# A change to a kernel

A Trainium2 kernel in Tile. Each change is traced through the code before it is run; then its result is given, and at the end why.

## The inputs

From the reference program:

~~~python
D_MODEL = 1024
BATCH = 1
SEQ = 256
DEPTH = 2
N_BRANCH = 4
BRANCH_W = D_MODEL // 4
POOL_WINDOWS = (2, 4, 8, 16)
POOL_GW = BRANCH_W // len(POOL_WINDOWS)
CONV_W = 3
DA_HEADS = 4
DA_HEAD_DIM = BRANCH_W // (2 * DA_HEADS)
DA_V_DIM = 2 * DA_HEAD_DIM
ROPE_THETA = 10000.0
Q_BLOCK = 128
SG_CHUNK = 128
SG_GROUPS = 4
SG_GW = BRANCH_W // SG_GROUPS
N_GROUPS = 4
EXPERTS_PER_GROUP = 4
N_EXPERTS = N_GROUPS * EXPERTS_PER_GROUP
TOP_K = 2
EXPERT_HIDDEN = 256
IN_COLS = BRANCH_W + 3 * BRANCH_W + 3 * BRANCH_W + 2 * BRANCH_W + N_BRANCH * D_MODEL
LN_EPS = 1e-5
NEG_INF = -1e30
DEEPNORM_ALPHA = (2 * DEPTH) ** 0.25
DEEPNORM_BETA = (8 * DEPTH) ** -0.25
kernel_name = 'hybrid_gated_pool_conv_diffattn_sgmlp_hmoe'
_drawn_inputs = setup_inputs
def setup_inputs(seed: int = 0) -> dict:
    key = jax.random.key(seed)
    ks = jax.random.split(key, 32)
    f32 = jnp.float32
    L = DEPTH
    def nrm(k, shape, scale):
        return jax.random.normal(k, shape, f32) * scale
    return {
        'x': nrm(ks[0], (BATCH, SEQ, D_MODEL), 1.0),
        'w_in': nrm(ks[1], (L, D_MODEL, IN_COLS), D_MODEL ** -0.5),
        'pool_w': nrm(ks[2], (L, len(POOL_WINDOWS), POOL_GW, POOL_GW), POOL_GW ** -0.5),
        'pool_scale': 1.0 + nrm(ks[3], (L, BRANCH_W), 0.02),
        'conv_w': nrm(ks[4], (L, CONV_W, BRANCH_W), CONV_W ** -0.5),
        'lam_q1': nrm(ks[5], (L, DA_HEAD_DIM), 0.1),
        'lam_k1': nrm(ks[6], (L, DA_HEAD_DIM), 0.1),
        'lam_q2': nrm(ks[7], (L, DA_HEAD_DIM), 0.1),
        'lam_k2': nrm(ks[8], (L, DA_HEAD_DIM), 0.1),
        'subln_g': 1.0 + nrm(ks[9], (L, DA_V_DIM), 0.02),
        'sg_ln_g': 1.0 + nrm(ks[10], (L, BRANCH_W), 0.02),
        'sg_ln_b': nrm(ks[11], (L, BRANCH_W), 0.02),
        'sg_w': nrm(ks[12], (L, SG_GROUPS, SG_CHUNK, SG_CHUNK), SG_CHUNK ** -0.5),
        'sg_b': 1.0 + nrm(ks[13], (L, SG_GROUPS, SG_CHUNK), 0.02),
        'w_branch': nrm(ks[14], (L, N_BRANCH, BRANCH_W, D_MODEL), BRANCH_W ** -0.5),
        'w_o': nrm(ks[15], (L, D_MODEL, D_MODEL), D_MODEL ** -0.5 * DEEPNORM_BETA),
        'ln1_g': 1.0 + nrm(ks[16], (L, D_MODEL), 0.02),
        'ln1_b': nrm(ks[17], (L, D_MODEL), 0.02),
        'w_rg': nrm(ks[18], (L, D_MODEL, N_GROUPS), D_MODEL ** -0.5),
        'b_rg': nrm(ks[19], (L, N_GROUPS), 0.01),
        'w_re': nrm(ks[20], (L, N_GROUPS, D_MODEL, EXPERTS_PER_GROUP), D_MODEL ** -0.5),
        'b_re': nrm(ks[21], (L, N_GROUPS, EXPERTS_PER_GROUP), 0.01),
        'w_gate': nrm(ks[22], (L, N_EXPERTS, D_MODEL, EXPERT_HIDDEN), D_MODEL ** -0.5),
        'w_up': nrm(ks[23], (L, N_EXPERTS, D_MODEL, EXPERT_HIDDEN), D_MODEL ** -0.5),
        'w_down': nrm(ks[24], (L, N_EXPERTS, EXPERT_HIDDEN, D_MODEL), EXPERT_HIDDEN ** -0.5 * DEEPNORM_BETA),
        'ln2_g': 1.0 + nrm(ks[25], (L, D_MODEL), 0.02),
        'ln2_b': nrm(ks[26], (L, D_MODEL), 0.02),
    }
def setup_inputs(seed=0):
    import zlib
    import numpy as np
    out = dict(_drawn_inputs(seed))
    spreads = {}
    factors = {'pool_scale': 8.0,
     'lam_q1': 3.562,
     'lam_k1': 3.184,
     'lam_q2': 3.397,
     'lam_k2': 6.155,
     'subln_g': 7.321,
     'sg_ln_g': 31.405,
     'sg_ln_b': 29.984,
     'sg_b': 21.436,
     'b_rg': 6.313,
     'b_re': 25.624}
    for name, (base, spread) in spreads.items():
        noise = np.random.default_rng([zlib.crc32(name.encode()), seed]).standard_normal(out[name].shape)
        drawn = base * np.exp(spread * noise) if base else spread * noise
        out[name] = __import__('jax').numpy.asarray(drawn.astype(out[name].dtype))
    for name, factor in factors.items():
        out[name] = (out[name] * factor).astype(out[name].dtype)
    return out
~~~

## The kernel

This version passes the check below. Parts that the changes do not touch are left out, as marked.

~~~python
import math
from contextlib import ExitStack, nullcontext
import numpy as np
import concourse.bass as bass
import concourse.tile as tile
from concourse import mybir
from concourse._compat import with_exitstack
F32 = mybir.dt.float32
F32R = mybir.dt.float32r
BF16 = mybir.dt.bfloat16
I32 = mybir.dt.int32
AF = mybir.ActivationFunctionType
OP = mybir.AluOpType
AX = mybir.AxisListType
L = 2
S = 256
D = 1024
P = 128
KD = D // P
ALPHA = (2 * L) ** 0.25
EPS = 1e-5
NU = 81
SCALE = 32 ** -0.5
RAW = 4
SPL = 8
CAP = 64
MORE = 32
NE = 16
NP = NE // 2
CYCLE = RAW + SPL
FIRST = CYCLE + 3
WARM = 10
FIRST_E = 33
C_COS, C_SIN, C_RC, C_IOTA, C_ODD, C_ID, C_REV, C_15 = 0, 256, 512, 544, 800, 802, 930, 934
C_N = 950
W_PS, W_CW, W_SB, W_R, W_WS, W_PW, W_G1, W_B1 = 0, 2, 8, 12, 172, 684, 940, 948
W_N = 956
B_SUB, B_SG, B_SBB, B_R, B_LAM = 0, 256, 512, 768, 788
B_N = 916
def unit_names():
    n = [("p", c) for c in ("u", "vv", "v", "q", "k", "pool", "gb", "gc", "h")]
    for half in range(2):
        for bi, br in enumerate((0, 1, 3, 2)):
            n += [("t", br, half, 0), ("t", br, half, 1)]
            if bi % 2 == 0:
                n.append(("b", br, {0: 1, 3: 2}[br], half))
    n += [("o", kh, half) for kh in range(2) for half in range(2)]
    n += [("g", e, kh) if kh < 2 else ("d", e) for e in range(NE) for kh in range(3)]
    return n
@with_exitstack
def trunk(ctx: ExitStack, tc: tile.TileContext, x, xT, wu, rows, brow, lnp, cst, ut, out):
    nc = tc.nc
    V, A, G, T = nc.vector, nc.scalar, nc.gpsimd, nc.tensor
    dp = ctx.enter_context(tc.tile_pool(name="dp", bufs=1, space=bass.MemoryType.DRAM))
    x2d = dp.tile([P, 2, D], F32, name="x2d")
    cp = ctx.enter_context(tc.tile_pool(name="cp", bufs=1))
    raw_p = ctx.enter_context(tc.tile_pool(name="raw", bufs=RAW))
    sp_p = ctx.enter_context(tc.tile_pool(name="sp", bufs=SPL))
    mp = ctx.enter_context(tc.tile_pool(name="mp", bufs=1))
    big = ctx.enter_context(tc.tile_pool(name="big", bufs=1))
    sm = ctx.enter_context(tc.tile_pool(name="sm", bufs=2))
    ps_mm = ctx.enter_context(tc.tile_pool(name="ps_mm", bufs=4, space=bass.MemoryType.PSUM))
    ps_dn = ctx.enter_context(tc.tile_pool(name="ps_dn", bufs=2, space=bass.MemoryType.PSUM))
    ps_sm = ctx.enter_context(tc.tile_pool(name="ps_sm", bufs=2, space=bass.MemoryType.PSUM))
    uid = [0]
    def nm(s):
        uid[0] += 1
        return f"{s}{uid[0]}"
    def f32(ap):
        return ap.bitcast(F32)
    def split(src, hi, lo, eng=V):
        A.copy(hi, src)
        eng.tensor_tensor(lo, src, f32(hi), op=OP.subtract)
    def psum():
        return ps_mm.tile([P, 512], F32, tag="mm", name=nm("mm"))
    def psumd():
        return ps_dn.tile([P, 512], F32, tag="dn", name=nm("dn"))
    def psum2():
        return [psumd(), psumd()]
    def psums():
        return ps_sm.tile([P, 512], F32, tag="sm", name=nm("ps"))
    class Unit:
        def __init__(self, l, i, pieces=1, raw=None):
            self.raw = raw if raw is not None else raw_p.tile([P, 2048], F32, tag="raw", name=nm("raw"))
            for q in range(pieces):
                c = slice(q * 2048 // pieces, (q + 1) * 2048 // pieces)
                self.load = nc.sync.dma_start(self.raw[:, c], wu[l * NU + i][:, c])
            self.parts = {}
            self.pool = (0, 1) if l > 0 and i < 3 else (1,) if 3 <= i < 9 else ()
        def quarter(self, q):
            if q % 2 == 0:
                hl = sp_p.tile([P, 2, 1024], F32R, tag="sp", name=nm("sp"))
                self.parts[q // 2] = (hl[:, 0], hl[:, 1])
            c = slice(q % 2 * 512, q % 2 * 512 + 512)
            split(self.raw[:, q * 512:(q + 1) * 512], *(h[:, c] for h in self.parts[q // 2]))
        def half(self, q, eng=None):
            if q not in self.parts:
                eng = eng or (G if q in self.pool else V)
                hl = sp_p.tile([P, 2, 1024], F32R, tag="sp", name=nm("sp"))
                hi, lo = hl[:, 0], hl[:, 1]
                split(self.raw[:, q * 1024:(q + 1) * 1024], hi, lo, eng)
                self.parts[q] = (hi, lo)
            return self.parts[q]
        def views(self, q, k):
            w = 1024 // k
            hi, lo = self.half(q)
            return [(hi[:, i * w:(i + 1) * w], lo[:, i * w:(i + 1) * w]) for i in range(k)]
    def begin():
        xr = raw_p.tile([P, 2048], F32, tag="raw", name=nm("xr"))
        thi = big.tile([P, KD, S], F32R, tag="thi", name=nm("thi"))
        tlo = big.tile([P, KD, S], F32R, tag="tlo", name=nm("tlo"))
# ... lines 112 to 120 left out
    warm = mp.tile([P, 512], BF16, tag="T16b", name="warm")
# ... lines 122 to 127 left out
    cs = cp.tile([P, C_N], F32, name="cs")
    utb = cp.tile([P, 2, P], BF16, name="utb")
# ... lines 130 to 132 left out
    oneb = cp.tile([P, P], BF16, name="oneb")
    G.memset(oneb, 1.0)
    onef = cp.tile([P, P], F32, name="onef")
# ... lines 136 to 144 left out
    identb = cp.tile([P, P], BF16, name="identb")
    G.tensor_copy(identb, ident)
    maskb = utb[:, 1, :]
    idr = cp.tile([P, P], F32R, name="idr")
    G.tensor_copy(idr, ident)
    def rstd_of(var, n, tag):
        v = sm.tile([P, n], F32, tag=tag + "v", name=nm("v"))
        V.tensor_scalar(v, var, EPS, None, op0=OP.add)
        y = sm.tile([P, n], F32, tag=tag + "y", name=nm("y"))
        V.tensor_scalar(y.bitcast(I32), v.bitcast(I32), -0.5, 1597463007.0, op0=OP.mult, op1=OP.add)
        hv = sm.tile([P, n], F32, tag=tag + "hv", name=nm("hv"))
        V.tensor_scalar(hv, v, -0.5, None, op0=OP.mult)
        for _ in range(3):
            a = sm.tile([P, n], F32, tag=tag + "a", name=nm("a"))
# ... lines 159 to 163 left out
            y2 = sm.tile([P, n], F32, tag=tag + "y2", name=nm("y2"))
# ... lines 165 to 167 left out
    def three(ps, pairs, first=True, last=True):
        n = len(pairs) * 3
        i = 0
        for ah, al, bh, bl in pairs:
            for a, b in ((ah, bh), (al, bh), (ah, bl)):
                T.matmul(ps, a, b, start=(first and i == 0), stop=(last and i == n - 1))
                i += 1
    def stats(src, tag, w):
        st = sm.tile([P, len(src), 6], F32, tag=tag + "st", name=nm("st"))
        for i, s_ in enumerate(src):
            V.bn_stats(st[:, i, :], s_)
        mv = sm.tile([P, 2], F32, tag=tag + "mv", name=nm("mv"))
        V.bn_aggr(mv, st)
        return mv, rstd_of(mv[:, 1:2], 1, tag)
    def manual():
        return tc.manual_schedule(engines={mybir.EngineType.PE, mybir.EngineType.Activation, mybir.EngineType.DVE})
    HS = [slice(0, 512), slice(512, 1024)]
    def load_norm(l, i):
        r = []
        for j in range(2):
            r.append(mp.tile([P, D], F32, tag="gate", bufs=2, name=nm("lnp")))
            nc.sync.dma_start(r[j], lnp[l, i + j].partition_broadcast(P))
        return r
    def tr4(src, t, half, ks=range(4)):
        tp = psums()
        for k in ks:
            T.transpose(tp[:, k * P:(k + 1) * P], src[:, t, (half * 4 + k) * P:(half * 4 + k + 1) * P], ident)
        return tp.rearrange("p (k c) -> p k c", k=4)[:, ks[0]:ks[-1] + 1, :]
    def row_to_channels(src, dst, t, half, ks=range(4)):
        A.copy(dst[:, half * 4 + ks[0]:half * 4 + ks[-1] + 1, t * P:(t + 1) * P], tr4(src, t, half, ks))
    def row_to_parts(src, hi, lo, t, half):
        d = (slice(None), slice(half * 4, half * 4 + 4), slice(t * P, (t + 1) * P))
        split(tr4(src, t, half), hi[d], lo[d])
    class Norm:
        def __init__(self, st, mv=None):
            t_ = lambda s_, w=1: sm.tile([P, w], F32, tag="ln" + s_, name=nm("n" + s_))
            self.mv = mv
            if mv is None:
                self.mv = t_("mv", 2)
                V.bn_aggr(self.mv, st)
            self.v, self.y, self.hv, self.nmu, self.a = t_("v"), t_("y"), t_("hv"), t_("nmu"), t_("a")
            V.tensor_scalar(self.v, self.mv[:, 1:2], EPS, None, op0=OP.add)
            V.tensor_scalar(self.y.bitcast(I32), self.v.bitcast(I32), -0.5, 1597463007.0, op0=OP.mult, op1=OP.add)
            V.tensor_scalar(self.hv, self.v, -0.5, None, op0=OP.mult)
            if mv is None:
                V.tensor_scalar(self.nmu, self.mv[:, 0:1], -1.0, None, op0=OP.mult)
        def newton(self):
            V.scalar_tensor_tensor(self.a, self.y, self.hv[:, 0:1], self.y, op0=OP.mult, op1=OP.mult)
            V.scalar_tensor_tensor(self.y, self.a, 1.5, self.y, op0=OP.add, op1=OP.mult)
        def all(self):
            for _ in range(3):
                self.newton()
        def offset(self):
            self.nmr = sm.tile([P, 1], F32, tag="lnnmr", name=nm("nmr"))
            V.tensor_tensor(self.nmr, self.nmu, self.y, op=OP.mult)
        def scale(self, xs, g, src):
            return V.scalar_tensor_tensor(xs, src, self.mv[:, 0:1], g, op0=OP.subtract, op1=OP.mult)
        def shift(self, xs, b):
            return V.scalar_tensor_tensor(xs, xs, self.y[:, 0:1], b, op0=OP.mult, op1=OP.add)
    class Router:
        def __init__(self, nrm, sw, lg, t):
            self.nrm, self.sw, self.lg, self.t = nrm, sw, lg, t
        def new(self, s_, shape, dt=F32):
            return sm.tile([P] + shape, dt, tag="r" + s_, name=nm("r" + s_))
# ... lines 232 to 267 left out
        def both(self):
            self.sel = self.new("sel", [16], BF16)
            V.tensor_tensor(self.sel, *(s_.rearrange("p g e -> p (g e)") for s_ in self.sels), op=OP.add)
        def slot(self, rk):
            self.s16 = self.new("s16", [16])
            V.scalar_tensor_tensor(self.s16, rk, 1.0, self.sel, op0=OP.add, op1=OP.mult)
# ... lines 274 to 304 left out
    def step(gen, n=1):
        for _ in range(n):
            next(gen, None)
    def finish(*gens):
        left = list(gens)
        while left:
            left = [g for g in left if next(g, left) is not left]
    def slots_tile():
        return mp.tile([P, S], F32R, tag="QT", bufs=2, name=nm("QT"))
    def act_tile():
        return mp.tile([P, 256], F32, tag="yc", bufs=2, name=nm("si"))
    def parts_tile():
        return mp.tile([P, 2, 512], F32R, tag="gate", bufs=2, name=nm("yy"))
    def expert_act(ps, gate, si=None):
        si = si or act_tile()
        A.activation(si, ps[:, 0:256], AF.Silu)
        V.scalar_tensor_tensor(si, ps[:, 256:512], gate, si, op0=OP.mult, op1=OP.mult)
        return si
    def parts_of(ps, yy=None):
        yy = parts_tile() if yy is None else yy
        split(ps, yy[:, 0], yy[:, 1])
        return yy
    def tail(l, x_in, mhi, mlo, rw, wg, sw, unit, last):
        tks = [slice(0, P), slice(P, 2 * P)]
        x1 = big.tile([P, 2, D], F32, tag="xtok", name=nm("x1"))
        nc.sync.dma_start(x1, x_in)
        gb1 = load_norm(l, 0)
        rT = big.tile([P, KD, S], F32, tag="acc", name=nm("rT"))
        xh = big.tile([P, 2, D], F32R, tag="thi", name=nm("xh"))
        xl = big.tile([P, 2, D], F32R, tag="tlo", name=nm("xl"))
# ... lines 335 to 340 left out
        feed = [(e, j) for p in range(NP + 1) for e, j in
                ([(2 * p + i, j) for j in range(2) for i in range(2)] if p < NP else [])
                + ([(2 * p - 2 + i, 2) for i in range(2)] if p else [])]
        at = {f_: i for i, f_ in enumerate(feed)}
        us = []
        limit = len(feed) + (0 if last else 4)
        def look(n):
            while len(us) < min(n, limit):
                i = len(us)
                if i >= len(feed):
                    us.append(Unit(l + 1, i - len(feed)))
                else:
                    if i == 8:
                        two.append(mp.tile([P, 4096], F32, tag="T16a", name=nm("w2")))
                    if i in (8, 9):
                        r = two[0][:, (i - 8) * 2048:(i - 7) * 2048]
                    elif i == 10:
                        r = big.tile([P, 2048], F32, tag="acc", name=nm("w1"))
                    else:
                        r = None if (i if i < 8 else i - FIRST) % CYCLE in range(RAW) else sp_p.tile([P, 2048], F32, tag="sp", name=nm("wr"))
                    us.append(Unit(l, FIRST_E + 3 * feed[i][0] + feed[i][1], raw=r))
        two = []
        def raw(e, j):
            i = at[e, j]
            look(min(i + FIRST, FIRST + 8) if i < 11 else i + CYCLE)
            return us[i].raw
        def out_part(t, kh, half):
            three(po[t][half], [(mhi[:, 4 * kh + k, tks[t]], mlo[:, 4 * kh + k, tks[t]], *wo[kh, half][k]) for k in range(4)],
                  first=(kh == 0), last=(kh == 1))
        quarter = {}
        def out_quarter(t, half, q):
            c = slice(q * 256, (q + 1) * 256)
            quarter[q] = (po[t][half] if q == 0 else psumd())[:, :256]
            three(quarter[q], [(mhi[:, 4 * kh + k, tks[t]], mlo[:, 4 * kh + k, tks[t]], wo[kh, half][k][0][:, c], wo[kh, half][k][1][:, c])
                                      for kh in range(2) for k in range(4)])
        def res(t, half, st, qs=(0, 1)):
            c = slice(half * 512 + qs[0] * 256, half * 512 + qs[-1] * 256 + 256)
            ps = po[t][half] if len(qs) == 2 else quarter[qs[0]]
            V.scalar_tensor_tensor(x1[:, t, c], x1[:, t, c], ALPHA, ps, op0=OP.mult, op1=OP.add)
            for q in qs:
                V.bn_stats(st[:, 2 * half + q, :], x1[:, t, half * 512 + q * 256:half * 512 + (q + 1) * 256])
        def parts(t, half, n_):
            xs = x1[:, t, HS[half]]
            A.activation(xs, xs, AF.Identity, bias=n_.nmr, scale=n_.y)
            split(xs, xh[:, t, HS[half]], xl[:, t, HS[half]], G)
        def logits(lg, t, ks):
            for k in ks:
                T.matmul(lg, rT[:, k, tks[t]], wg[:, k, 0:20], start=(k == 0), stop=(k == KD - 1))
        Q = [mp.tile([P, NE, CAP], F32R, tag="qk", bufs=2, name=nm("Q")) for _ in range(2)]
        rts = [None, None]
        def rank(t):
            rk = psums()[:, :16]
            if t == 1:
                T.matmul(rk, oneb, rts[0].sel, start=True, stop=False)
            for i in range(2):
                T.matmul(rk, utb[:, 0, :], rts[t].sels[i].rearrange("p g e -> p (g e)"), start=(t == 0 and i == 0), stop=(i == 1))
            rts[t].both()
            rts[t].slot(rk)
        def slots(t, e0, n):
            V.tensor_tensor(Q[t][:, e0:e0 + n, :], iota[:, None, :CAP].to_broadcast([P, n, CAP]),
                            rts[t].s16[:, e0:e0 + n, None].to_broadcast([P, n, CAP]), op=OP.is_equal)
        xg = [None, None]
        pgs = {}
        def gather(c, k, t):
            if xg[c] is None:
                xg[c] = mp.tile([P, KD, 512], F32, tag="T16b" if c == 0 else "T16a", name=nm("xg"))
            if t == 0:
                pgs[k] = psumd() if c or k in (4, 6) else psums() if k == 5 else psum()
            for i, xx in enumerate((xh, xl)):
                T.matmul(pgs[k], xx[:, t, k * P:(k + 1) * P], Q[t][:, 8 * c:8 * c + 8, :].rearrange("p e s -> p (e s)"),
                         start=(t == 0 and i == 0), stop=(t == 1 and i == 1))
        def gathered(c, k):
            g_, b_ = rw[:, W_G1 + k:W_G1 + k + 1], rw[:, W_B1 + k:W_B1 + k + 1]
            if k % 2 == 0:
                A.activation(xg[c][:, k, :], pgs[k], AF.Identity, bias=b_, scale=g_)
            else:
                V.tensor_scalar(xg[c][:, k, :], pgs[k], g_, b_, op0=OP.mult, op1=OP.add)
        look(8)
        def keep_warm(q, n, ps):
            for _ in range(n):
                T.matmul(ps, idr, q[:, 0:8, :].rearrange("p e s -> p (e s)"), start=True, stop=True)
        with manual():
            st = [sm.tile([P, 4, 6], F32, tag=f"lnst{t}", name=nm("st")) for t in range(2)]
# ... lines 424 to 432 left out
            row_to_channels(x1, rT, 0, 1)
            lg0 = psumd()[:, :20]
            n0.all()
            n0.offset()
# ... lines 437 to 450 left out
            res(1, 1, st[1], (0,))
            lg1 = psumd()[:, :20]
            logits(lg1, 1, range(4))
            row_to_channels(x1, rT, 1, 1, range(0, 2))
# ... lines 455 to 472 left out
            slots(1, 0, 8)
            keep_warm(Q[0], 4, psums())
            for k in range(4):
                gather(0, k, 1)
# ... lines 477 to 484 left out
            gs = sm.tile([P, NP], F32, tag="gs", name=nm("gs"))
            key = sm.tile([P, 16], F32, tag="key", name=nm("key"))
            top = sm.tile([P, 9], F32, tag="top", name=nm("top"))
            topi = sm.tile([P, 9], I32, tag="topi", name=nm("topi"))
            ei = sm.tile([P, 8], I32, tag="ei", name=nm("ei"))
            def slot_gates():
                gp = psumd()[:, :NE * 2].rearrange("p (a b) -> p a b", b=4)
                for p_ in range(NP):
                    for t in range(2):
                        T.matmul(gp[:, p_, :], Q[t][:, 2 * p_:2 * p_ + 2, :].rearrange("p e s -> p (e s)"),
                                 rts[t].gh[:, 2 * p_:2 * p_ + 2, :].rearrange("p a b -> p (a b)"), start=(t == 0), stop=(t == 1))
                for j in range(2):
                    r = slice(j * CAP, (j + 1) * CAP)
                    V.tensor_reduce(gs[r, :], gp[r, :, 2 * j:2 * j + 2], axis=AX.X, op=OP.add)
            def counts():
                cn = psumd()[:, :16]
                for t in range(2):
                    T.matmul(cn, oneb, rts[t].sel, start=(t == 0), stop=(t == 1))
                V.scalar_tensor_tensor(key, cn, 16.0, down15, op0=OP.mult, op1=OP.add)
                V.max(top[:, 0:8], key)
                V.scalar_tensor_tensor(top[:, 8:9], top[:, 0:1], -16.0 * MORE, top[:, 1:2], op0=OP.add, op1=OP.max)
                V.tensor_copy(topi, top)
                V.tensor_scalar(ei, topi[:, 0:8], 15, None, op0=OP.bitwise_and)
                V.tensor_scalar(ei, ei, -3, 45 + l * NU + FIRST_E, op0=OP.mult, op1=OP.add)
            def spare(i, base, q, gt):
                oh = sm.tile([P, 16], F32, tag="oh", name=nm("oh"))
                V.tensor_scalar(oh, key, top[:, i:i + 1], None, op0=OP.is_equal)
                for t in range(2):
                    sg = sm.tile([P, 2], F32, tag="osg", name=nm("osg"))
                    for j, v in enumerate((rts[t].s16, rts[t].g16)):
                        m = sm.tile([P, 16], F32, tag="om", name=nm("om"))
                        V.tensor_tensor(m, v, oh, op=OP.mult)
                        V.tensor_reduce(sg[:, 0:1] if j == 0 else gt[:, t:t + 1], m, axis=AX.X, op=OP.add)
                    V.tensor_scalar(q[t].rearrange("p (j s) -> p j s", j=4),
                                    iota[:, None, base:base + MORE].to_broadcast([P, 4, MORE]), sg[:, 0:1], None, op0=OP.is_equal)
            def fetch(i, ww, wd):
                eu = nc.values_load(ei[0:1, i:i + 1], engines=(mybir.EngineType.SP,), min_val=l * NU + FIRST_E,
                                    max_val=l * NU + FIRST_E + 45)
                for j, w in enumerate((ww[:, 0:2048], ww[:, 2048:4096], wd)):
                    nc.sync.dma_start(w, wu[bass.ds(eu + j, 1)].rearrange("a p c -> p (a c)"))
            def gu(p, kh, ps):
                w = [raw(2 * p + j, kh) for j in range(2)]
                for k in range(4):
                    for j in range(2):
                        c = (p % 4) * P + j * CAP
                        T.matmul(ps[j * CAP:(j + 1) * CAP, :], xg[p // 4][:, 4 * kh + k, c:c + CAP],
                                 w[j][:, k * 512:(k + 1) * 512], start=(kh == 0 and k == 0), stop=(kh == 1 and k == 3))
            def down(p, aT, pd, halves=(0, 1)):
                w = [raw(2 * p + j, 2) for j in range(2)]
                for half in halves:
                    for k in range(2):
                        for j in range(2):
                            c = slice(j * CAP, (j + 1) * CAP)
                            T.matmul(pd[half][c, :], aT[:, k, c], w[j][:, k * 1024 + half * 512:k * 1024 + (half + 1) * 512],
                                     start=(k == 0), stop=(k == 1))
            def scatter(p, qt, yy, halves=(0, 1), ts=(0, 1)):
                for half in halves:
                    for t in ts:
                        for i in range(2):
                            T.matmul(acc[t][half], qt[:, tks[t]], yy[half][:, i], start=(p == 0 and i == 0), stop=(p == NP - 1 and i == 1))
            def residual_parts(t):
                hl = big.tile([P, 2, D], F32R, tag="acc", name=nm("hl"))
                A.mul(hl[:, 0], x1[:, t, :], ALPHA)
                V.scalar_tensor_tensor(hl[:, 1], x1[:, t, :], ALPHA, f32(hl[:, 0]), op0=OP.mult, op1=OP.subtract)
                return hl
            def residual_mm(t, hl):
                for half in range(2):
                    for i in range(2):
                        T.matmul(acc[t][half], idr, hl[:, i, HS[half]], start=False, stop=False)
            def start(p):
                ps = psums()
                gu(p, 0, ps)
                return ps
            def turn(p, si, todo=None, qt=None):
                tp = psums()
                for t in range(2):
                    T.transpose(tp[:, tks[t]], f32(Q[t][:, 2 * p:2 * p + 2, :].rearrange("p e s -> p (e s)")), ident)
                if todo:
                    scatter(*todo)
                for j in range(2):
                    T.transpose(tp[:, S + j * P:S + (j + 1) * P], si[:, j * P:(j + 1) * P], ident)
                aT = mp.tile([P, 2, P], F32, tag="aT", bufs=2, name=nm("aT"))
                A.copy(aT, tp[:, S:].rearrange("p (j q) -> p j q", j=2))
                qt = qt or slots_tile()
                A.copy(qt, tp[:, :S])
                return qt, aT
            def end(p, ps, si=None):
                gu(p, 1, ps)
                return expert_act(ps, gs[:, p:p + 1], si)
            def out_(p, qt, aT):
                pd = [psumd(), psumd()]
                down(p, aT, pd)
                return p, qt, [parts_of(pd[half]) for half in range(2)]
            ps = start(0)
            gu(0, 1, ps)
            slot_gates()
            si = expert_act(ps, gs[:, 0:1])
            counts()
            for t in range(2):
# ... lines 584 to 587 left out
            acc = None
            todo = None
            more = {1: (0, 1, 2, 3), 2: (4, 5, 6, 7)}
            def pair(p, si, todo, ps=None):
                ps = ps or start(p + 1)
                qt, aT = turn(p, si)
                if todo:
                    scatter(*todo)
                si = end(p + 1, ps)
                for k in more.get(p, ()):
                    for t in range(2):
                        gather(1, k, t)
                    gathered(1, k)
                return si, out_(p, qt, aT)
            si, todo = pair(0, si, None)
            acc = [[psum(), psum()] for _ in range(2)]
            for p in range(1, 4):
                si, todo = pair(p, si, todo)
                if p == 1:
                    most = nc.values_load(topi[0:1, 0:1], min_val=0, max_val=16 * S + 15)
                    rest = nc.values_load(topi[0:1, 8:9], min_val=-16 * MORE, max_val=16 * S + 15)
            oo = big.tile([P, 1040], F32, tag="tlo", name=nm("oo"))
# ... lines 610 to 612 left out
            ww = mp.tile([P, 4096], F32, tag="T16b", name=nm("ow"))
            wd = big.tile([P, 2048], F32, tag="thi", name=nm("od"))
        with tc.If(most > 16 * CAP + 15):
            fetch(0, ww, wd)
        with manual():
            hl = residual_parts(0)
            si, todo = pair(4, si, todo)
            residual_mm(0, hl)
            hl = residual_parts(1)
            si, todo = pair(5, si, todo)
            residual_mm(1, hl)
            gb2 = big.tile([P, 2, D], F32, tag="acc", name=nm("lnp"))
            nc.sync.dma_start(gb2, lnp[l, 2:4].partition_broadcast(P))
            ps = start(7)
            scatter(*todo)
        look(limit)
        qt, si7, yy = slots_tile(), act_tile(), [parts_tile() for _ in range(2)]
        def turn6():
            return turn(6, si, qt=qt)[1]
        def end6():
            end(7, ps, si7)
        def out6(aT, half):
            pd = {half: psumd()}
            down(6, aT, pd, (half,))
            parts_of(pd[half], yy[half])
        todo = 6, qt, yy
        overflow(topi, (most, rest), spare, fetch, ww, wd, oo, fq, fg, x1, acc,
                 (turn6, end6, out6, lambda: scatter(*todo, (0, 1), (0,))))
        si = si7
        with manual():
            if last:
                A.activation(gs[:, 0:1], gs[:, 0:1], AF.Square)
            qt, aT = turn(7, si)
            scatter(*todo, (0,), (1,))
            pd = [psumd(), psumd()]
            down(7, aT, pd)
            yl_ = big.tile([P, 2, 2, 512], F32R, tag="xtok", name=nm("yl"))
            yy = []
            for half in range(2):
                yy.append(parts_of(pd[half], yl_[:, half]))
            scatter(*todo, (1,), (1,))
            for t in range(2):
                scatter(7, qt, yy, (0, 1), (t,))
            y = mp.tile([P, 2, D], F32, tag="T16a", name=nm("y"))
            if not last:
                nhi = big.tile([P, KD, S], F32R, tag="thi", name=nm("nhi"))
                nlo = big.tile([P, KD, S], F32R, tag="tlo", name=nm("nlo"))
            def split_next(n):
                for i in n if not last else ():
                    for q in range(2):
                        us[len(feed) + i].half(q, G)
            split_next((0, 1))
            if not last:
                keep_warm(Q[0], 18, psumd())
            st = [sm.tile([P, 2, 6], F32, tag=f"lnst{t}", name=nm("st")) for t in range(2)]
            def done(t, half):
                if last:
                    nc.sync.dma_start(out[t * P:(t + 1) * P, HS[half]], y[:, t, HS[half]])
                else:
                    row_to_parts(y, nhi, nlo, t, half)
            def scale(n_, t, half):
                n_.scale(y[:, t, HS[half]], gb2[:, 0, HS[half]], acc[t][half])
            def shift(n_, t, half):
                n_.shift(y[:, t, HS[half]], gb2[:, 1, HS[half]])
            def norm2(t):
                n_ = Norm(st[t])
                n_.newton()
                for half in range(2):
                    scale(n_, t, half)
                    n_.newton()
                for half in range(2):
                    shift(n_, t, half)
            for half in range(2):
                V.bn_stats(st[0][:, half, :], acc[0][half])
            if last:
                sq = sm.tile([P, 6], F32, tag="sq", name=nm("sq"))
# ... lines 689 to 692 left out
                nmu = sm.tile([P, 1], F32, tag="nmu2", name=nm("nmu"))
# ... lines 694 to 719 left out
                done(1, 1)
            else:
                norm2(0)
                for half in range(2):
# ... lines 724 to 729 left out
                nc.sync.dma_start(x2d, y)
        return None if last else (x2d, nhi, nlo, us[len(feed):])
    def overflow(topi, counts, spare, fetch, ww, wd, oo, q, gt, x1, acc, pair):
        tks = [slice(0, P), slice(P, 2 * P)]
# ... lines 734 to 736 left out
        su = oo[:, 512:576]
        si = oo[:, 576:704]
        aT = oo[:, 704:768].rearrange("p (k s) -> p k s", k=2)
        yo = sp_p.tile([P, 2, 2, 256], F32R, tag="sp", name=nm("yo"))
        qt = slots_tile()
        def chunk(i, base, pair=None):
            if i or base > CAP:
                fetch(i, ww, wd)
                spare(i, base, q, gt)
            pg = psumd()[:, :256]
            for t in range(2):
                for j in range(4):
                    T.matmul(pg[rows4[j], :], q[t][:, :MORE], x1[:, t, j * 256:(j + 1) * 256], start=(t == 0), stop=(t == 1))
            A.copy(xt, pg)
            if pair:
                at = pair[0]()
            tp = psumd()[:, :S]
            for t in range(2):
                T.transpose(tp[:, tks[t]], q[t], ident)
            V.tensor_copy(qt, tp)
            tp = psumd()[:, :S]
            for h in range(2):
                T.transpose(tp[:, tks[h]], xt[:, tks[h]], ident)
            A.copy(xs.rearrange("p (j h) s -> p h j s", h=2), tp.rearrange("p (h j s) -> p h j s", h=2, j=4))
            if pair:
                pair[2](at, 0)
            gp = psumd()[:, :1]
            for t in range(2):
                T.matmul(gp, q[t], gt[:, t:t + 1], start=(t == 0), stop=(t == 1))
            g_ = sm.tile([P, 1], F32, tag="og", name=nm("og"))
            V.tensor_copy(g_, gp)
            ps = psumd()[:, :P].rearrange("p (g c) -> p g c", g=2)
            wv = ww.rearrange("p (k g j c) -> p k j g c", k=KD, g=2, j=4)
            for k in range(KD):
                for j in range(4):
                    T.matmul(ps[rows4[j]], xs[:, k, :], wv[:, k, j], start=(k == 0), stop=(k == KD - 1))
            A.activation(su, ps[:, 0, :], AF.Silu)
            V.scalar_tensor_tensor(si.rearrange("p (b c) -> p b c", b=2), ps[:, 1:2, :].to_broadcast([P, 2, 64]), g_[:, 0:1],
                                   su[:, None, :].to_broadcast([P, 2, 64]), op0=OP.mult, op1=OP.mult)
            if pair:
                pair[2](at, 1)
            tp = psumd()[:, :P]
            T.transpose(tp, si, ident)
            for b in range(2):
                r = slice(b * 64, b * 64 + 64)
                A.copy(aT[r], tp[r].rearrange("p (k b s) -> p b k s", k=2, b=2)[:, b])
            if pair:
                pair[1]()
            pd = psumd()[:, :256]
            for k in range(2):
                for j in range(4):
                    T.matmul(pd[rows4[j], :], aT[:, k, :], wd[:, k * 1024 + j * 256:k * 1024 + (j + 1) * 256],
                             start=(k == 0), stop=(k == 1))
            for b in range(2):
                A.mul(yo[:, 0, b], pd, odd[:, b:b + 1])
                V.scalar_tensor_tensor(yo[:, 1, b], pd, odd[:, b:b + 1], f32(yo[:, 0, b]), op0=OP.mult, op1=OP.subtract)
            if pair:
                pair[3]()
            for t in range(2):
                for half in range(2):
                    r = slice(half * 64, half * 64 + 64)
                    for i_ in range(2):
                        T.matmul(acc[t][half], qt[r, tks[t]], yo[r, i_].rearrange("p b c -> p (b c)"), start=False, stop=False)
        def past(base, i):
            if base == CAP and i == 0:
                with tc.If(counts[0] > 16 * CAP + 15) as c:
                    with manual():
                        chunk(0, CAP, pair)
                    with tc.If(counts[1] > 16 * CAP + 15):
                        past(CAP + MORE, 0)
                        past(CAP, 1)
                with c.Else(), manual():
                    at = pair[0]()
                    pair[1]()
                    for half in range(2):
                        pair[2](at, half)
                    pair[3]()
                return
            k_ = nc.values_load(topi[0:1, i:i + 1], min_val=0, max_val=16 * S + 15)
# ... lines 816 to 823 left out
    def layer(l, x_in, thi, tlo, last, early):
        nxt_u = [0]
        def unit():
            i = nxt_u[0]
            nxt_u[0] += 1
            if i < len(early):
                return early[i]
            return Unit(l, i)
        lam_init = 0.8 - 0.6 * math.exp(-0.3 * l)
        tks = [slice(0, P), slice(P, 2 * P)]
        merged = big.tile([P, 2, D], F32, tag="acc", name=nm("acc"))
        mhi = mlo = None
        if True:
            us = [unit() for _ in range(2)]
            rw = big.tile([P, W_N], F32, tag="rw", name=nm("rw"))
            bc = big.tile([P, B_N], F32, tag="bc", name=nm("bc"))
            with tc.issue_after(early[3].load.ins) if l == 0 else nullcontext():
                nc.sync.dma_start(rw, rows[l])
                nc.sync.dma_start(bc, brow[l].partition_broadcast(P))
            misc = big.tile([P, 2048], F32, tag="xtok", name=nm("misc"))
# ... lines 844 to 846 left out
            ps = {}
            for i, q, t in [(i, q, t) for i in range(2) for q in range(4) for t in range(2)] if l == 0 else \
                    [(i, q, t) for t in range(2) for i in range(2) for q in range(4)]:
                if q == 0:
# ... lines 851 to 865 left out
            wg = big.tile([P, KD, 40], F32, tag="wg", name=nm("wg"))
            V.tensor_tensor(wg[:, :, 0:20], wr, rw[:, W_G1:W_G1 + 8, None].to_broadcast([P, KD, 20]), op=OP.mult)
            V.tensor_tensor(wg[:, :, 20:40], wr, rw[:, W_B1:W_B1 + 8, None].to_broadcast([P, KD, 20]), op=OP.mult)
            wsum = sm.tile([P, 40], F32, tag="wsum", name=nm("wsum"))
            V.tensor_reduce(wsum, wg.rearrange("p k c -> p c k"), axis=AX.X, op=OP.add)
            pw = psums()[:, :40]
            T.matmul(pw, onef, wsum, start=True, stop=True)
            sw = sm.tile([P, 40], F32, tag="sw", name=nm("sw"))
            V.tensor_copy(sw[:, 0:20], pw[:, 0:20])
            V.tensor_tensor(sw[:, 20:40], pw[:, 20:40], bc[:, B_R:B_R + 20], op=OP.add)
            def proj_ch():
                u = unit()
                res = [psum()[:, :S] for _ in range(2)]
                for q in range(2):
                    for j in range(2):
                        c = slice(j * P, (j + 1) * P)
                        three(res[j], [(w[0][:, c], w[1][:, c], thi[:, 4 * q + k, :], tlo[:, 4 * q + k, :])
                                       for k, w in enumerate(u.views(q, 4))], first=(q == 0), last=(q == 1))
                return res
            yhl = mp.tile([P, 2, 4, 2, S], F32R, tag="T16b", name=nm("yhl"))
            yh = [yhl[:, 0, b_] for b_ in range(4)]
            yl = [yhl[:, 1, b_] for b_ in range(4)]
            scr = mp.tile([P, 2 * 1024 + 4 * 272 * 2], F32, tag="T16a", name=nm("scr"))
            sc_n = [0]
            ct_n = [0]
            def ct():
                i = ct_n[0] % 4
                ct_n[0] += 1
                return scr[:, 2048 + i * 544:2048 + (i + 1) * 544].rearrange("p (j t) -> p j t", j=2)
            rot = []
            for name in ("q", "k"):
                res = proj_ch()
                src = mp.tile([P, 2, S], F32, tag="qk", bufs=2, name=nm("qk"))
# ... lines 899 to 907 left out
            def get_lam(after):
                pr = sm.tile([P, 2, 32], F32, tag="lam", name=nm("pr"))
# ... lines 910 to 912 left out
                ls = sm.tile([P, 2], F32, tag="ls", name=nm("ls"))
                V.tensor_reduce(ls, pr, axis=AX.X, op=OP.add)
                le = sm.tile([P, 2], F32, tag="le", name=nm("le"))
                with tc.issue_after(after.ins):
                    A.activation(le, ls, AF.Exp)
                lam = sm.tile([P, 1], F32, tag="lm", name=nm("lm"))
# ... lines 919 to 922 left out
            for t in range(2):
                nk = (t + 1) * P
                po = psums()[:, :256]
                for hp in range(2):
# ... lines 927 to 934 left out
                    mx = sm.tile([P, 2, 2], F32, tag="mx", name=nm("mx"))
# ... lines 936 to 941 left out
                    den = sm.tile([P, 2, 2], F32, tag="den", name=nm("den"))
# ... lines 943 to 958 left out
                    aT = mp.tile([P, 2, 256], F32, tag="aT", bufs=2, name=nm("aT"))[:, :, :nk]
# ... lines 960 to 965 left out
                sq = mp.tile([P, 256], F32, tag="yc", bufs=2, name=nm("sq"))
                A.activation(sq, po, AF.Square, scale=0.125)
                ssum = sm.tile([P, 4], F32, tag="ssum", name=nm("ssum"))
                V.tensor_reduce(ssum, sq.rearrange("p (h e) -> p h e", h=4), axis=AX.X, op=OP.add)
                rs = rstd_of(ssum, 4, "rms")
                yc = mp.tile([P, 256], F32, tag="yc", bufs=2, name=nm("yc"))
# ... lines 972 to 978 left out
            PADW = 16
# ... lines 980 to 1030 left out
            for t in range(2):
                vv = uv[:, t, 256:]
                mv, rs = stats([vv], "sgl", 256)
                vn = mp.tile([P, 256], F32, tag="yc", bufs=2, name=nm("vn"))
# ... lines 1035 to 1037 left out
                yd = mp.tile([P, 256], F32, tag="yc", bufs=2, name=nm("yd"))
# ... lines 1039 to 1049 left out
            for half in range(2):
                wb = None
                for bi, br in enumerate((0, 1, 3, 2)):
                    g_ = mp.tile([P, 2, 512], F32, tag="gate", bufs=2, name=nm("gate"))
# ... lines 1054 to 1073 left out
                if half == 0:
                    mhl = mp.tile([P, 2, KD, S], F32R, tag="T16a", name=nm("mhl"))
# ... lines 1076 to 1088 left out
def constants():
# ... lines 1090 to 1094 left out
    si = np.sin(ang.astype(np.float64)).astype(np.float32).T
    c[:, C_COS:C_COS + 256] = np.tile(co, (8, 1))
    c[:, C_SIN:C_SIN + 256] = np.tile(np.concatenate([-si, si], 0), (4, 1))
# ... lines 1098 to 1116 left out
COLS = {"pool": 0, "gb": 256, "gc": 512, "h": 768, "q": 1024, "k": 1280, "v": 1536, "u": 1792, "vv": 2048}
def kernel(**inputs):
    import concourse.bacc as bacc
    from concourse.bass_utils import run_bass_kernel_spmd
    I = {k: np.asarray(v) for k, v in inputs.items()}
    f = np.float32
    def kt(w):
        k = w.shape[0] // P
        return w.reshape(k, P, w.shape[1]).transpose(1, 0, 2).reshape(P, 2048)
# ... lines 1126 to 1149 left out
    for l in range(L):
# ... lines 1151 to 1161 left out
        brow[l, B_SUB:B_SUB + 256] = np.tile(I["subln_g"][l], 4)
# ... lines 1163 to 1179 left out
    for name, a in arrs.items():
        a = np.ascontiguousarray(a)
        arrays[f"in_{name}_dram"] = a
        args.append(nc.dram_tensor(f"in_{name}_dram", a.shape, mybir.dt.from_np(a.dtype), kind="ExternalInput").ap())
    args.append(nc.dram_tensor("out_0_dram", (S, D), F32, kind="ExternalOutput").ap())
# ... lines 1185 to 1189 left out
~~~

## The check

Each version is built for the chip and then run in the instruction-level simulator with its race detector on. The run must end, and the outputs must be finite and agree with the reference within bounds. A version can fail by a data race, a semaphore race, a deadlock, NaN or inf, wrong values, a read of memory that it has not written, or a refusal by the build. The simulator fills memory that was never written with NaN and refuses most reads of bytes that still belong to an earlier tile. Tile gives a tile its slot at its first write; tiles of one tag take their slots in the order in which the code first writes them, while other ready work may be reordered; a deadlock over slots is found when the kernel is built. The race detector takes semaphore waits and drains, with what follows from them, as order. Queue order serves between TensorE's matmuls and transposes, except in the row-tile case below; on another engine it does not order a compute instruction's write after an earlier compute instruction's read, whatever the distance. It also counts as data races, when nothing orders them, two engines on one PSUM bank and 32-partition quadrant, reads included; two matmuls from different row tiles of one tiling mode into one bank and quadrant; and two Pool instructions in which different Q7 cores both read or both write the same 16 partitions, the cores being counted from each operand's start partition. A wait on an engine's compute instruction covers its earlier compute instructions. Most reads of SBUF or PSUM bytes last written under another tensor's name are refused, padding included.

## Change 1, to the kernel above

~~~diff
--- before.py
+++ after.py
@@ -311,6 +311,8 @@
             left = [g for g in left if next(g, left) is not left]
     def slots_tile():
         return mp.tile([P, S], F32R, tag="QT", bufs=2, name=nm("QT"))
+    def acts_tile():
+        return mp.tile([P, 2, P], F32, tag="aT", bufs=2, name=nm("aT"))
     def act_tile():
         return mp.tile([P, 256], F32, tag="yc", bufs=2, name=nm("si"))
     def parts_tile():
@@ -555,15 +557,13 @@
                 ps = psums()
                 gu(p, 0, ps)
                 return ps
-            def turn(p, si, todo=None, qt=None):
+            def turn(p, si, qt=None, aT=None):
                 tp = psums()
                 for t in range(2):
                     T.transpose(tp[:, tks[t]], f32(Q[t][:, 2 * p:2 * p + 2, :].rearrange("p e s -> p (e s)")), ident)
-                if todo:
-                    scatter(*todo)
                 for j in range(2):
                     T.transpose(tp[:, S + j * P:S + (j + 1) * P], si[:, j * P:(j + 1) * P], ident)
-                aT = mp.tile([P, 2, P], F32, tag="aT", bufs=2, name=nm("aT"))
+                aT = aT or acts_tile()
                 A.copy(aT, tp[:, S:].rearrange("p (j q) -> p j q", j=2))
                 qt = qt or slots_tile()
                 A.copy(qt, tp[:, :S])
@@ -627,6 +627,8 @@
             scatter(*todo)
         look(limit)
         qt, si7, yy = slots_tile(), act_tile(), [parts_tile() for _ in range(2)]
+        qt7, aT7 = slots_tile(), acts_tile()
+        todo = 6, qt, yy
         def turn6():
             return turn(6, si, qt=qt)[1]
         def end6():
@@ -635,24 +637,24 @@
             pd = {half: psumd()}
             down(6, aT, pd, (half,))
             parts_of(pd[half], yy[half])
-        todo = 6, qt, yy
+        def turn7():
+            scatter(*todo, (0, 1), (0,))
+            turn(7, si7, qt7, aT7)
         overflow(topi, (most, rest), spare, fetch, ww, wd, oo, fq, fg, x1, acc,
-                 (turn6, end6, out6, lambda: scatter(*todo, (0, 1), (0,))))
-        si = si7
+                 (turn6, end6, out6, turn7))
         with manual():
             if last:
                 A.activation(gs[:, 0:1], gs[:, 0:1], AF.Square)
-            qt, aT = turn(7, si)
             scatter(*todo, (0,), (1,))
             pd = [psumd(), psumd()]
-            down(7, aT, pd)
+            down(7, aT7, pd)
             yl_ = big.tile([P, 2, 2, 512], F32R, tag="xtok", name=nm("yl"))
             yy = []
             for half in range(2):
                 yy.append(parts_of(pd[half], yl_[:, half]))
             scatter(*todo, (1,), (1,))
             for t in range(2):
-                scatter(7, qt, yy, (0, 1), (t,))
+                scatter(7, qt7, yy, (0, 1), (t,))
             y = mp.tile([P, 2, D], F32, tag="T16a", name=nm("y"))
             if not last:
                 nhi = big.tile([P, KD, S], F32R, tag="thi", name=nm("nhi"))
@@ -737,8 +739,9 @@
         su = oo[:, 512:576]
         si = oo[:, 576:704]
         aT = oo[:, 704:768].rearrange("p (k s) -> p k s", k=2)
-        yo = sp_p.tile([P, 2, 2, 256], F32R, tag="sp", name=nm("yo"))
-        qt = slots_tile()
+        yq = sp_p.tile([P, 1280], F32R, tag="sp", name=nm("yq"))
+        yo = yq[:, 0:1024].rearrange("p (i b c) -> p i b c", i=2, b=2)
+        qt = yq[:, 1024:1280]
         def chunk(i, base, pair=None):
             if i or base > CAP:
                 fetch(i, ww, wd)
@@ -758,13 +761,13 @@
             for h in range(2):
                 T.transpose(tp[:, tks[h]], xt[:, tks[h]], ident)
             A.copy(xs.rearrange("p (j h) s -> p h j s", h=2), tp.rearrange("p (h j s) -> p h j s", h=2, j=4))
-            if pair:
-                pair[2](at, 0)
             gp = psumd()[:, :1]
             for t in range(2):
                 T.matmul(gp, q[t], gt[:, t:t + 1], start=(t == 0), stop=(t == 1))
             g_ = sm.tile([P, 1], F32, tag="og", name=nm("og"))
             V.tensor_copy(g_, gp)
+            if pair:
+                pair[1]()
             ps = psumd()[:, :P].rearrange("p (g c) -> p g c", g=2)
             wv = ww.rearrange("p (k g j c) -> p k j g c", k=KD, g=2, j=4)
             for k in range(KD):
@@ -774,14 +777,14 @@
             V.scalar_tensor_tensor(si.rearrange("p (b c) -> p b c", b=2), ps[:, 1:2, :].to_broadcast([P, 2, 64]), g_[:, 0:1],
                                    su[:, None, :].to_broadcast([P, 2, 64]), op0=OP.mult, op1=OP.mult)
             if pair:
-                pair[2](at, 1)
-            tp = psumd()[:, :P]
+                pair[2](at, 0)
+            tp = psums()[:, :P]
             T.transpose(tp, si, ident)
             for b in range(2):
                 r = slice(b * 64, b * 64 + 64)
                 A.copy(aT[r], tp[r].rearrange("p (k b s) -> p b k s", k=2, b=2)[:, b])
             if pair:
-                pair[1]()
+                pair[2](at, 1)
             pd = psumd()[:, :256]
             for k in range(2):
                 for j in range(4):
~~~

### Trace

1. The diff, hunk by hunk.
   - `acts_tile()` is added: [P, 2, P] F32, tag "aT", bufs=2.
   - `turn` loses `todo` and gains `aT`. The `scatter(*todo)` inside it goes.
   - `qt7, aT7` are created before `overflow` (tags QT and aT), and `todo = 6, qt, yy` moves up.
   - `turn7` does the t=0 scatter of pair 6 and then `turn(7, si7, qt7, aT7)`. It becomes `pair[3]`.
   - After `overflow`, `down` and `scatter` use `aT7` and `qt7`.
   - In `overflow`, `yo` and `qt` become slices of one sp tile `yq` [P, 1280].
   - In `chunk`, the order of end6 and the two out6 halves changes, and the `si` transpose moves from `psumd()` to `psums()`.

2. Do all callers match the new signature? `pair` calls `turn(p, si)`. turn6 calls `turn(6, si, qt=qt)[1]`. turn7 passes `qt7, aT7` in positions three and four. No printed call passes `todo`. `aT = aT or acts_tile()` has the form of the existing `qt or slots_tile()`. turn6 reads `si` when called; the deleted `si = si7` came after `overflow`, so it still sees pair 6's activations. Lines 689-692 and 694-719 are left out, so a use of `si` or `aT` there cannot be seen.

3. QT slots (2). qt4 and qt5 are read by scatter(4) in `pair(5, ...)` and by `scatter(*todo)` before `look(limit)`. Then qt6 and qt7 are first written, one slot each. Does a third tile want a slot while both live? The old `qt = slots_tile()` in `overflow` is gone, and the later scatters only read. The tag holds exactly two.

4. aT slots (2). Each branch makes its own pair 6 tile. In the If: aT6a takes one slot and aT7 the other. aT6a's last reader is `down(6, aT, pd, (1,))`, inside the branch. In the Else: aT7 keeps its slot and aT6b takes the one aT6a gave back. Two suffice.
   Could an Else write overtake a reader of the old tenant? `A.copy(aT, tp[...])` must wait for PE transposes issued after down(5) and scatter(5), and a wait on an engine's compute instruction covers its earlier compute instructions. That covers qt7 too, whatever the branch bookkeeping does.

5. sp slots (8). Which tenant does `yq` replace? Feed indices with sp storage run 31-38, then 43-47. The last five replace 31-35, so `yq` needs 36. Group p=6 starts at 34, so 36 is (12, 1), read by `gu(6, 1)` in `end(6)` inside `pair(5, ...)`, ahead of `overflow`. `yq` is now first written earlier in `chunk`, by `V.tensor_copy(qt, tp)`, whose input comes from PE transposes later than those reads. Size: 1280 × 4 = 5120 bytes against the tag's 8192.

6. Slices of `yq`. `yo` covers elements 0-1023 as i=2, b=2, c=256, and `qt` covers 1024-1279. They do not overlap. `yo[r, i_]` is [64, 2, 256], contiguous, and flattens to 512. For half 1, `qt[r, tks[t]]` and `yo[r, i_]` both start at partition 64. Both are F32R. The name behind all these bytes is yq, and `qt` plus the four `yo` parts are written before the final matmuls read them. A nested chunk rewrites `qt` after the former chunk's matmuls, an ordinary tracked write after read.

7. `psums()` has two slots. The ps of start(7) is read by end6 in both branches, so assume it holds a slot through the whole If. The other slot then serves turn6's tp, the chunk's tp and turn7's tp. turn6's tp is emptied by two `A.copy` before the next one's first write. The chunk's tp is emptied by `A.copy(aT[r], ...)` for b = 0, 1, before `pair[3]`. turn7's tp is emptied by its own two copies, and a nested chunk comes after them. Every wait points backward in the manual order, so no cycle forms.

8. `psumd()` has two slots. The new order in the chunk is gp (read by `g_`), ps (read by Silu and by the `V.scalar_tensor_tensor`), out6 half 0 (read by its split), out6 half 1 (split), pd (read by `A.mul` and V). When out6 half 0 is written, gp is spent; when half 1 is written, ps is spent; when pd is written, half 0 is spent. In the Else only the two out6 tiles exist.

9. end6 now precedes out6 half 0. Does anything feed it from out6? It reads `ps`, xg[1], raws 42 and 43, and `gs`, and writes si7. si7 takes si5's yc slot, which turn(5) had read; si6 keeps the other. Raws 44 and 45 for down(6) are separate tiles. turn7 reads si7 after end6 in both branches, since `pair[1]` precedes `pair[3]` in each.

10. Accumulation. turn7 adds pair 6 for t=0, both halves; the two later calls add t=1, half 0 and then half 1. Each term of pair 6 enters once. Pair 7 enters by `scatter(7, qt7, yy, ...)`, with `stop` only there. The chunk's matmuls have start=False and now follow turn7's transposes, which go to a different bank. The Trainium skill's PSUM page says a `first_mm` clears bits only in its own bank and written quadrants, so the acc bits survive.

11. Row tiles. The chunk's last matmuls use rows 0-63 for acc[t][0] and rows 64-127 for acc[t][1], so one bank never sees two row tiles of that mode. The moved `T.transpose(tp, si, ident)` is a full 128-row operation in its own bank, so PE queue order serves against its neighbours.

12. Reads after `overflow`. `down(7, aT7, pd)` and `scatter(7, qt7, ...)` read tiles written in either branch. `scatter(*todo, (0,), (1,))` reads yy and qt6 in the same way, and both branches write all of qt7 and aT7: turn's copies cover 256 columns each.

13. Left-out lines. `fq`, `fg`, `xt`, `xs`, `rows4`, `odd` and the body of `past` are not printed in full. The diff touches none of them.

14. Weighing. No fault was found on the printed lines. The riskiest new access is the write of aT7 and qt7 inside both branches with the read outside. The line that closes it is `turn(7, si7, qt7, aT7)` as `pair[3]`, called in both arms, with slots vacated by PE reads older than the transposes the copies wait on. Next is the shared `psums()` slot in the chunk, closed by `A.copy(aT[r], ...)` before `pair[3]`. The forecast is that the version passes.

Verdict before the run: it passes the check (chance of passing: 86 in 100).

### Result

The version deadlocked.

~~~text
DeadlockException: Deadlock detected!
Tile ps536_3107 (needed by I-3000, BassTileConditionalBlock from kernel.py::808) is waiting for a slot of tag 'sm' of pool 'ps_sm' (bufs=2); only 1 of that tag's slots is held (by ps501_2843), but this control-flow block can't start until as many are free as its body uses.
If the tiles on a line above must be live at the same time, raise bufs= for their tag or give some of them another tag.
  line 1188, in kernel: with tile.TileContext(nc, schedule_with_timeline_sim=True) as tc:
~~~

## Trying a fix

Tag 'sm' has two slots. By the diff's offsets, line 808 is the nested `with tc.If(counts[1] > 16 * CAP + 15):`. Counting `nm` calls onward from ps501, `ps = start(7)`, gives ps536 as the `si` transpose's tile in that block's first chunk. The Else arm's `end6` still reads ps501, so one slot stays held throughout the If arm. The block wants its whole need free before it starts: by the message two, against one free. Step 7 assumed successive reuse of the free slot and missed this rule. The changed line `tp = psums()[:, :P]` also runs in nested chunks, which previously took no 'sm' tile. They must take none again. Only the chunk with `pair` interleaves out6, so only that chunk keeps `psums()`; the others can use `psumd()`.

~~~diff
--- before.py
+++ after.py
@@ -779,5 +779,5 @@
             if pair:
                 pair[2](at, 0)
-            tp = psums()[:, :P]
+            tp = (psums if pair else psumd)()[:, :P]
             T.transpose(tp, si, ident)
             for b in range(2):
~~~

Nested chunks then ask for no 'sm' slot, so ps501 cannot hold up the line 808 block. Their 'dn' order becomes gp, ps, tp, pd, each spent before its slot is needed again, as in the kernel before the change. The pair chunk keeps its layout, and no slot is added. What remains is the Else arm, which now writes two 'sm' tiles and a fresh aT beside aT7; a deadlock there could have been hidden. Passing is more likely. Chance of passing: 77 in 100.

The patched version passed the check.

The pass shows that freeing the nested chunks of 'sm' tiles suffices; the patched version was not run on a chip. Their `si` transpose returns to `psumd()`, a part of the change given up. The pair chunk keeps `psums()`. "They must take none again" is unproven: one tile might have fitted. Tying ps536 to the first nested chunk assumes that the left-out lines of `overflow` and `past` call `nm` nowhere; in layer 0 the printed calls alone reach 536.

## Why change 1 failed

The rule that decides the case is in the message: here the nested control-flow block cannot start until as many slots of tag 'sm' are free as its body uses. In the kernel before the change, `chunk` took its PSUM tiles from `psumd()`, so the nested block asked for no printed 'sm' tile and could start beside the tile that `end6` reads. How two slots came to be charged for nested tiles used one after another is not shown.

On a chip. The build stops while the instructions are being ordered, so no program exists and nothing reaches a chip.

The trace in hindsight. Step 7 went wrong. It rightly assumed that start(7)'s `ps` holds a slot "through the whole If", but it granted the other slot tile by tile and never asked what a control-flow block must have free before it starts. It dismissed the nested chunks with "a nested chunk comes after them", although `past(CAP + MORE, 0)` and `past(CAP, 1)` sit inside a second `tc.If`. Its sentence "Every wait points backward in the manual order" fails too: the nested block waits while ps501 is held, and ps501 has a reader in the later Else arm. Listing 'sm' tiles per block would have shown the nested body's new demand.

Step 14 repeats the error by closing the shared slot with `A.copy(aT[r], ...)`, which empties a tile inside a body but frees nothing before the block starts. For the pair chunk itself the succession of step 7 was sound: the patched version keeps its `tp` in `psums()` and passes. The recount of step 5 (36 is (12, 1); raws 43-47 in sp) stands.

To carry over. When a change gives a Tile control-flow body a further tile of some pool tag, whether added or moved there, count for every block, nested ones included, the slots its body uses against those held by tiles live across it. Showing that the body's tiles follow one another does not prove that the block can start.
